# A change to a kernel

A Trainium2 kernel in raw Bass. Each change is traced through the code before it is run; then its result is given, and at the end why.

## The inputs

From the reference program:

~~~python
D_MODEL = 1024
BATCH = 1
SEQ = 512
DEPTH = 1
D_MIX = D_MODEL
D_HG = D_MIX // 2
HG_HEAD_DIM = 128
HG_HEADS = D_HG // HG_HEAD_DIM
D_RG = D_MIX - D_HG
RG_BLOCKS = 8
RG_BLOCK_DIM = D_RG // RG_BLOCKS
RG_CONV_W = 4
RG_CONV_LEFT = RG_CONV_W // 2
RG_C = 8.0
D_FF = 2816
CHUNK = 64
EPS = 1e-6
N_MOD = 9
IN_COLS = 5 * D_HG + 2 * D_RG
kernel_name = "hymba_hgrn2_rglru_macaron_adaln"
~~~

The reference program's inputs, by name, type and shape:

~~~text
x: float32 [1, 512, 1024]
c: float32 [1, 1024]
w_ada: float32 [1, 1024, 9216]
b_ada: float32 [1, 9216]
ffn1_norm: float32 [1, 1024]
ffn1_w1: float32 [1, 1024, 2816]
ffn1_w3: float32 [1, 1024, 2816]
ffn1_w2: float32 [1, 2816, 1024]
mix_norm: float32 [1, 1024]
w_in: float32 [1, 1024, 3584]
hg_lb_fwd: float32 [2, 512]
hg_lb_bwd: float32 [2, 512]
hg_out_norm: float32 [1, 128]
rg_conv_w: float32 [1, 4, 512]
rg_conv_b: float32 [1, 512]
rg_wa_fwd: float32 [1, 8, 64, 64]
rg_ba_fwd: float32 [1, 512]
rg_wx_fwd: float32 [1, 8, 64, 64]
rg_bx_fwd: float32 [1, 512]
rg_lam_fwd: float32 [1, 512]
rg_wa_bwd: float32 [1, 8, 64, 64]
rg_ba_bwd: float32 [1, 512]
rg_wx_bwd: float32 [1, 8, 64, 64]
rg_bx_bwd: float32 [1, 512]
rg_lam_bwd: float32 [1, 512]
w_out: float32 [1, 1024, 1024]
ffn2_norm: float32 [1, 1024]
ffn2_w1: float32 [1, 1024, 2816]
ffn2_w3: float32 [1, 1024, 2816]
ffn2_w2: float32 [1, 2816, 1024]
final_norm: float32 [1024]
~~~

## The kernel

This version passes the check below. Parts that the changes do not touch are left out, as marked.

~~~python
from contextlib import ExitStack
import numpy as np
import concourse.bass as bass
from concourse import mybir
F32 = mybir.dt.float32
F32R = mybir.dt.float32r
U8 = mybir.dt.uint8
ALU = mybir.AluOpType
# ... lines 9 to 14 stand in the diff
KF = FF // P
TC = T // P
HEADS = 4
RT = 4
# ... lines 19 to 21 left out
HALF_UNITS = KF // 2
PAIR_UNITS = HALF_UNITS - 4
LEVELS = (64, 32, 16, 8, 4, 2, 1)
U_FFN1 = 0
U_MIX = U_FFN1 + 3 * KF
N_Z = 28
U_OUT = U_MIX + N_Z
U_FFN2 = U_OUT + 8
# ... lines 30 to 36 left out
OUT_BLOCKS = ([(k, o) for k in range(6) for o in range(4)] + [(k, o) for k in range(5) for o in (4, 5)]
              + [(k, o) for k in (6, 7) for o in range(4)] + [(k, o) for k in (5, 6, 7) for o in (4, 5)]
              + [(k, o) for o in (6, 7) for k in range(KD)])
Z_COLUMN = {"q": 0, "f": 512, "b": 1024, "v": 1536, "g": 2048, "rx": 2560, "gate": 3072}
BLOCKS = 4
COLUMNS = 32
# ... lines 43 to 51 left out
def build(nc, xt, wu, wada, c_rows, vecs_in, bd_in, consts_in, out):
    with ExitStack() as ctx:
        place = [nc.sbuf_base + (-nc.sbuf_base) % 64]
        def at(name, shape, dt, offset):
            n = int(np.prod(shape[1:])) * (1 if dt == U8 else 4)
            return nc.alloc_sbuf_tensor_at(name, shape, dt, offset=offset), offset + (n + 63) // 64 * 64
# ... lines 58 to 60 left out
        def sem(name):
            return ctx.enter_context(nc.semaphore(name))
        x = sb("x", [P, KD, T])
        h_at = place[0]
        hhi = sb("hhi", [P, KD, T], F32R)
        hlo = sb("hlo", [P, KD, T], F32R)
# ... lines 67 to 70 left out
        ident = sb("ident", [P, P])
        ones = sb("ones", [P, P])
        epst = sb("epst", [P, 1])
        cs32 = sb("cs32", [P, KD, COLUMNS])
        mods = sb("mods", [P, N_MOD * KD])
        scale = sb("scale", [P, 3 * KD])
        gates = sb("gates", [P, 3 * KD])
        rms = sb("rms", [P, TC])
        rinv = sb("rinv", [P, TC])
        tmp = sb("tmp", [P, 2, T])
# ... lines 81 to 85 left out
        arena = place[0]
# ... lines 87 to 94 left out
        sq, off = at("sq", [P, 4, T], F32, off)
        silu_sb, off = at("silu_sb", [P, T], F32, off)
        g32, off = at("g32", [P, T], F32, off)
        sq0, _ = at("sq0", [P, KD, T], F32, off)
        ada, off = at("ada", [P, 4, D], F32, off)
        rows, _ = at("rows", [P, 2, T], F32, off)
# ... lines 101 to 107 stand in the diff
        vn, off = at("vn", [P, TC, T], F32, off)
        pt, off = at("pt", [P, TC * TC, P], F32, off)
# ... lines 110 to 125 left out
        hr, _ = at("hr", [P, RT, T], F32, off - RT * (T + 4) * 4)
        gg, _ = at("gg", [P, RT, T], F32, off)
        ra, off = at("ra", [P, RT, T], F32, off)
        on, _ = at("on", [P, HEADS, T], F32, off)
# ... lines 130 to 134 left out
        psum = ctx.enter_context(nc.psum_tensor("psum", [P, 8, T], F32))
        bank = [psum[:, b, :] for b in range(8)]
        def modq(q):
            return bank[6][:, 4 + 4 * q:8 + 4 * q]
# ... lines 139 to 147 stand in the diff
        rows_done, rows_copied, rows_added = sem("rows_done"), sem("rows_copied"), sem("rows_added")
        block_summed, block_ready, cs32_zero = sem("block_summed"), sem("block_ready"), sem("cs32_zero")
        extra_loaded = [sem(f"extra_loaded{i}") for i in range(2)]
        ada_loaded = [sem(f"ada_loaded{i}") for i in range(4)]
        raw_loaded = [sem(f"raw_loaded{i}") for i in range(2)]
        hi_done, lo_done, unit_used = sem("hi_done"), sem("lo_done"), sem("unit_used")
        ones_set, cs_done, small_done = sem("ones_set"), sem("cs_done"), sem("small_done")
        ada_added, mod_ready = sem("ada_added"), sem("mod_ready")
        cols_ready = sem("cols_ready")
        c_loaded, csr_done = sem("c_loaded"), sem("csr_done")
        sq_done, sq_added, sq_used = sem("sq_done"), sem("sq_added"), sem("sq_used")
        rms_done, rinv_done = sem("rms_done"), sem("rinv_done")
        rb_done, htmp_done = sem("rb_done"), sem("htmp_done")
# ... lines 161 to 166 stand in the diff
        conv_step, xc_ready = sem("conv_step"), sem("xc_ready")
        gates_summed, gate_evac, tanh_done, a_done = sem("gates_summed"), sem("gate_evac"), sem("tanh_done"), sem("a_done")
        a2_done, one_a2, root_done = sem("a2_done"), sem("one_a2"), sem("root_done")
        rg_step, rg_scanned = sem("rg_step"), sem("rg_scanned")
        clamped, k_done, ln_done = sem("clamped"), sem("k_done"), sem("ln_done")
# ... lines 172 to 177 left out
        on_step, on_done, yrg_done, yhi_done, y_ready = (sem("on_step"), sem("on_done"), sem("yrg_done"),
                                                         sem("yhi_done"), sem("y_ready"))
        def vec(name, i=0, n=1):
            return vecs[:, VEC[name] + i:VEC[name] + i + n]
        def mod(name, i=0, n=1):
            m = MODS.index(name) * KD + i
            return mods[:, m:m + n]
        SHIFT = ("sh1", "sh2", "sh3")
        STEPS = 4 + len(LEVELS)
# ... lines 187 to 205 left out
        def _(sp_):
# ... lines 207 to 212 left out
            for q in range(BLOCKS):
# ... lines 214 to 217 left out
                if q < 2:
                    for u in range(2):
                        sp_.dma_start((raw, raw2)[q][:, u, :], wu[2 * q + u]
                                      ).then_inc((raw_loaded, extra_loaded)[q][u], 16)
            with sp_.Fori(2, N_UNITS // 2) as j:
                for s in range(2):
# ... lines 224 to 247 stand in the diff
            for k in range(8):
                if k >= 4:
# ... lines 250 to 254 left out
                    pool.dma_start(ada[:, k % 4, :], wada[bass.ds(8 * j + k, 1)].rearrange("a p n -> p (a n)")
                                   ).then_inc(ada_loaded[k % 4], 16)
# ... lines 257 to 263 stand in the diff
            def square_a(dr, ct):
                gi = RT * dr + ct
# ... lines 266 to 277 left out
        def _(act):
            def hi(j, slot):
                act.wait_ge(raw_loaded[slot], 16 if isinstance(j, int) and j == 0 else 16 * j)
                if not (isinstance(j, int) and j == 0):
                    act.wait_ge(unit_used, 2 * j + (slot - 1))
                nc.scalar.activation(whi[:, slot, :], raw[:, slot, :], ACT.Copy).then_inc(hi_done, 1)
            def hi_u(u):
# ... lines 285 to 296 stand in the diff
            def hi_extra(slot):
                act.wait_ge(extra_loaded[slot], 16)
                nc.scalar.activation(whi2[:, slot, :], raw2[:, slot, :], ACT.Copy).then_inc(hi_done, 1)
            def first_h(d):
                act.wait_ge(block_ready, 2 * (d // 2) + 1)
                act.wait_ge(htmp_done, d + 1)
                nc.scalar.activation(hhi[:, d, :], tmp[:, d % 2, :], ACT.Identity, bias=mod("sh1", d)).then_inc(hhi_done, 1)
            def rows_copy(q):
                act.wait_ge(rows_done, 2 * q + 1)
# ... lines 306 to 316 stand in the diff
                nc.scalar.activation(whi[:, slot, :], raw[:, slot, :], ACT.Copy).then_inc(hi_done, 1)
            def up_step(n, f, fp, i):
                j = (U_FFN1, U_FFN2)[n] // 2 + 2 * i + fp
                is_early = isinstance(f, int) and KF * n + f < 2
# ... lines 321 to 345 left out
            def ffn_down(n):
                norm = (1, 3)[n]
                u0 = (U_FFN1, U_FFN2)[n] + 2 * KF
# ... lines 349 to 353 left out
                for half in range(2):
                    u = u0 + HALF_UNITS * half
                    hi_u(u + 2)
                    if half:
                        for d in range(4):
                            square(norm, d)
                    with act.Fori(0, (PAIR_UNITS if half else HALF_UNITS - 1) // 2) as i:
# ... lines 361 to 372 stand in the diff
            nc.scalar.preload_act_table(ACT.Sqrt)
            for d in range(KD):
# ... lines 375 to 381 stand in the diff
            first_h(1)
            rows_copy(1)
# ... lines 384 to 390 left out
            rows_copy(3)
            for d in range(6, 8):
# ... lines 393 to 399 stand in the diff
                return bank[m % 2]
            def z_post(m):
                what, i = Z_UNITS[m]
                hi_u(U_MIX + m + 2)
                if what == "v":
                    if i == 3:
                        act.wait_ge(unit_used, U_MIX + m + 1)
                        for c in range(TC):
                            nc.scalar.activation(vn[:, c, :], bank[2 + c], ACT.Copy, scale=0.5).then_inc(v_copied, 1)
                    return
                src = z_bank(m)
                if what == "rx":
                    nc.scalar.activation(rxp[:, i, 2:2 + T], src, ACT.Copy).then_inc(z_evac, 1)
                elif what == "g":
                    nc.scalar.activation(sg[:, i, :], src, ACT.Tanh, scale=0.5).then_inc(z_evac, 1)
                elif what == "gate":
                    act.wait_ge(rg_scanned, RT + i + 1)
                    nc.scalar.activation(gg[:, i, :], src, ACT.Copy).then_inc(z_evac, 1)
                else:
                    if what == "q" and i >= 2:
                        act.wait_ge(qk_done, 10 * (i - 1))
                        act.wait_ge(scored, STEPS * (i - 1))
                    slot = {"f": 0, "q": 1, "b": 2}[what]
                    nc.scalar.activation(w3[:, i % 2, slot, :], src, ACT.Tanh, scale=0.5).then_inc(z_evac, 1)
            def logs(h):
                if h:
                    act.wait_ge(cum_ready, 2 * h)
                for lane in range(2):
                    c = 4 * lane + h
                    act.wait_ge(clamped, 2 * h + lane + 1)
                    nc.scalar.activation(lg[:, 517 * lane:517 * lane + T], w3[:, h % 2, 2 * lane, :], ACT.Ln,
                                         bias=lbm[:, c:c + 1], scale=omh[:, c:c + 1]).then_inc(ln_done, 1)
# ... lines 432 to 512 left out
            def o_root(h):
                act.wait_ge(osum_done, h + 1)
                nc.scalar.activation(rms[:], sums(4), ACT.Sqrt, bias=epst[:],
                                     scale=1.0 / P).then_inc(orms_done, 1)
# ... lines 517 to 519 left out
            def y_upper(k):
                if k < RT:
                    act.wait_ge(yrg_done, k + 1)
                else:
                    act.wait_ge(on_done, k - 3)
# ... lines 525 to 531 stand in the diff
            for ct in range(1, RT):
                z_post(4 + ct)
# ... lines 534 to 607 left out
            y_upper(6)
# ... lines 609 to 621 stand in the diff
        def _(dve):
            def lo(j, slot):
                dve.wait_ge(hi_done, 2 * j + (slot + 1))
                nc.vector.tensor_tensor(wlo[:, slot, :], raw[:, slot, :], whi[:, slot, :],
                                        ALU.subtract).then_inc(lo_done, 1)
            def lo_u(u):
                if u < N_UNITS:
                    lo(u // 2, u % 2)
# ... lines 630 to 673 left out
            def lower_extra(slot):
                dve.wait_ge(hi_done, 3 + slot)
                nc.vector.tensor_tensor(wlo2[:, slot, :], raw2[:, slot, :], whi2[:, slot, :], ALU.subtract
                                        ).then_inc(lo_done, 1)
# ... lines 678 to 696 stand in the diff
                after_first = not (isinstance(f, int) and KF * n + f == 0)
                if after_first:
                    lo(j + 1, 0)
                for k in ks[0:2]:
# ... lines 701 to 714 left out
            def update(n, d, src):
                if n == 1:
                    dve.wait_ge(unit_used, U_OUT + max(OUT_BLOCKS.index((KD - 1, d)) // 8 + 1, 5 + (d > 1)))
                else:
                    dve.wait_ge(unit_used, (U_FFN1, U_FFN2)[n // 2] + 2 * KF + HALF_UNITS
# ... lines 720 to 725 stand in the diff
                nc.vector.tensor_scalar(gates[:, KD * n:KD * n + KD], mod(g, 0, KD), (0.5, 1.0, 0.5)[n], None,
                                        ALU.mult).then_inc(cols_ready, 1)
                if sc:
                    nc.vector.scalar_tensor_tensor(scale[:, KD * (n + 1):KD * (n + 2)], mod(sc, 0, KD), 1.0,
                                                   vec(f"norm{n + 1}", 0, KD), ALU.add, ALU.mult).then_inc(cols_ready, 1)
            def ffn_down(n):
                branch, u0 = (0, 2)[n], (U_FFN1, U_FFN2)[n] + 2 * KF
                columns(branch)
                dve.wait_ge(cols_ready, (2, 5)[n])
                for half in range(2):
# ... lines 736 to 739 left out
                    if half:
                        for d in range(4):
                            update(branch, d, bank[4 + d])
                    with dve.Fori(0, (PAIR_UNITS if half else HALF_UNITS - 1) // 2) as i:
# ... lines 744 to 755 stand in the diff
            dve.wait_ge(vecs_loaded, 32)
# ... lines 757 to 823 left out
            with dve.Fori(8, KF // 2) as i:
# ... lines 825 to 831 stand in the diff
            conv = [0]
# ... lines 833 to 868 left out
            def z_post(m):
                what, i = Z_UNITS[m]
                lo_u(U_MIX + m + 2)
                if what in "qg":
                    dst = w3[:, i % 2, 1, :] if what == "q" else sg[:, i, :]
                    dve.wait_ge(z_evac, EVACS[m])
                    nc.vector.scalar_tensor_tensor(dst, dst, 1.0, bank[m % 2], ALU.add, ALU.mult).then_inc(zq_done, 1)
                if what in "fb":
                    t = w3[:, i % 2, 2 * "fb".index(what), :]
                    dve.wait_ge(z_evac, EVACS[m])
                    nc.vector.tensor_scalar(t, t, TANH_MIN, None, ALU.max).then_inc(clamped, 1)
# ... lines 880 to 963 left out
            def y_lower(k):
# ... lines 965 to 971 stand in the diff
                convolve(m - 2)
            dve.wait_ge(mix_loaded, 48)
            nc.vector.tensor_copy(masks[:].rearrange("p a t -> p (a t)"), mask_f).then_inc(masks_set, 1)
            z_post(6)
# ... lines 976 to 1071 left out
            rms_inverse(3, orms_done, orinv_done)
            o_norm(3)
            lo_u(U_OUT + 5)
# ... lines 1075 to 1097 stand in the diff
                a, b = up[:, slot, col:col + P], low[:, slot, col:col + P]
                nc.tensor.matmul(dst, a, rhi, start=start, stop=False)
                nc.tensor.matmul(dst, a, rlo, start=False, stop=False)
                return nc.tensor.matmul(dst, b, rhi, start=False, stop=stop)
# ... lines 1102 to 1118 stand in the diff
                    if not (isinstance(f, int) and f < 2) or n:
                        pe.wait_ge((silu_done, gate_prod)[s], f + (KF * n - 1))
                    for k in range(KD):
                        ins = three(bank[2 * s + fp], s, k * P, hhi[:, k, :], hlo[:, k, :], k == 0, k == KD - 1)
                    ins.then_inc(unit_used, 1)
            def down_unit(half, slot, rhs, first, last, wait_for):
                wait_for()
                for t in range(2):
# ... lines 1127 to 1133 stand in the diff
            def ffn_down(n):
                u0 = (U_FFN1, U_FFN2)[n] + 2 * KF
                for half in range(2):
                    u = u0 + HALF_UNITS * half
                    def wait_for(u=u, half=half):
                        pe.wait_ge(lo_done, u + 1)
                        if half == 0:
                            pe.wait_ge(glo_done, KF * n + 2)
                            pe.wait_ge(mod_ready, N_MOD - 2)
# ... lines 1143 to 1149 stand in the diff
                                pe.wait_ge(lo_done, 2 * i + (v + 1))
                                if half == 0:
                                    pe.wait_ge(glo_done, 4 * i + (KF * n + 4 + 2 * s))
                            down_unit(half, v % 2, rhs_of(4 * i + (2 + 2 * s)), False, False, wait_in)
                    if half == 0:
                        for s in range(2):
                            v = u + HALF_UNITS - 2 + s
                            def wait_last(v=v, s=s):
# ... lines 1158 to 1194 stand in the diff
                                           start=True, stop=True)
                return ins
            def norm_rb(n):
                pe.wait_ge(rinv_done, n + 1)
                spread_roots(rb(n)).then_inc(rb_done, 1)
            pe.wait_ge(vecs_loaded, 32)
            pe.wait_ge(ones_set, 2)
            def block_rows(q, r):
# ... lines 1203 to 1205 left out
                for g in range(4):
                    k = 4 * r + g
                    pe.wait_ge(first_loaded[4 * q + k // 2], 16)
                    at_ = slice(COLUMNS * g, COLUMNS * g + COLUMNS)
# ... lines 1210 to 1267 left out
                first_unit(u, range(6, 8))
            with pe.Fori(1, KF // 2) as i:
# ... lines 1270 to 1290 stand in the diff
                        ins = nc.tensor.matmul(dst, hlo[:, k, cc], a, start=False, stop=(k == KD - 1))
                else:
                    if part == 0 and m >= 4:
                        pe.wait_ge(z_evac, EVACS[m - 2])
                        if Z_UNITS[m - 2] in QG_COUNT:
# ... lines 1296 to 1304 stand in the diff
                z_half(m, 1)
            def gate_sums(dr, ct):
                gi = RT * dr + ct
                pe.wait_ge(xc_ready, ct + 1)
                pe.wait_ge(mix_loaded, 48)
                if gi:
                    pe.wait_ge(gate_evac, 2 * (gi - (dr and ct > 0)))
                if dr:
                    pe.wait_ge(v_copied, 2)
                for w in range(2):
                    ins = nc.tensor.matmul(bank[gate_bank(dr, ct) + w], bd[:, 2 * dr + w, ct, :], xc[:, ct, :],
                                           start=True, stop=True)
                ins.then_inc(gates_summed, 1)
            def scores(h, s):
# ... lines 1319 to 1323 left out
                dst = bank[4 + (STEPS * h + s) % 2]
# ... lines 1325 to 1369 left out
            def out_blocks(first, behind):
                for n in range(first, behind):
                    k, o = OUT_BLOCKS[n]
                    u = U_OUT + n // 8
                    if n % 8 == 0:
                        pe.wait_ge(lo_done, u + 1)
                    if n == 0:
                        pe.wait_ge(z_evac, EVACS[-1])
# ... lines 1378 to 1391 stand in the diff
            for r in range(HEADS):
# ... lines 1393 to 1415 left out
            pv(3)
            out_blocks(24, 26)
# ... lines 1418 to 1434 stand in the diff
    return b[k, o].reshape(-1, 8, P, P).transpose(0, 2, 1, 3).reshape(-1, P, UNIT)
def _col_units(w):
# ... lines 1437 to 1492 left out
~~~

## The check

Each version is built for the chip and then run in the instruction-level simulator with its race detector on. The run must end, and the outputs must be finite and agree with the reference within bounds. A version can fail by a data race, a semaphore race, a deadlock, NaN or inf, wrong values, a read of memory that it has not written, or a refusal by the build. The simulator fills memory that was never written with NaN and refuses most reads of bytes that still belong to an earlier tile.

## Change 1, to the kernel above

~~~diff
--- before.py
+++ after.py
@@ -9,6 +9,7 @@
 ACT = mybir.ActivationFunctionType
 P = 128
 T = 512
+HT = T // 2
 D = 1024
 FF = 2816
 KD = D // P
@@ -101,7 +102,7 @@
         off += 4 * D
         csr, off = at("csr", [P, D], F32, off)
         modt, off = at("modt", [P, KD], F32, off)
-        outt, _ = at("outt", [P, KD, T], F32, arena)
+        outt, _ = at("outt", [P, KD, T], F32, h_at)
         yhi, _ = at("yhi", [P, KD, T], F32R, h_at)
         ylo, _ = at("ylo", [P, KD, T], F32R, h_at + KD * T * 4)
         off = arena
@@ -139,9 +140,31 @@
         def of_block(t, q):
             return t[:, 0:2 * KD].rearrange("p (m d) -> p m d", m=2)[:, :, 2 * q:2 * q + 2]
         def sums(n):
-            return bank[(6, 6, 0, 6, 7)[n]][:, 0:TC]
+            return bank[6 if n == 0 else 7][:, 0:TC]
         def rb(n):
-            return bank[(7, 7, 1, 7, 7)[n]]
+            return bank[7]
+        def cols(hf):
+            return slice(hf * HT, hf * HT + HT)
+        def half_sums(n, hf):
+            return bank[((6, 7), (0, 3), (6, 7))[n - 1][hf]][:, 0:2]
+        def half_rb(n, hf):
+            return bank[((0, 1), (1, 4), (0, 1))[n - 1][hf]][:, 0:HT]
+        def half_out(n, d, hf):
+            return bank[((4, 5), (6, 7), (4, 5))[n - 1][hf]][:, (d - 6) * HT:(d - 5) * HT]
+        def squares_at(n):
+            return KD + 10 * (n - 1)
+        def added_at(n):
+            return 4 + 3 * (n - 1)
+        def used_at(n):
+            return 3 + 4 * (n - 1)
+        def roots_at(n):
+            return 1 + 2 * (n - 1)
+        def x_at(n, d, hf=0):
+            return 10 * (n - 1) + d + 1 + 2 * hf
+        def tile_at(n, d, hf):
+            if n == 1:
+                return KD + (d + 5 if d >= 4 else d + 1 + 4 * hf)
+            return KD + 12 + d + 1 + KD * hf
         vecs_loaded, mix_loaded = sem("vecs_loaded"), sem("mix_loaded")
         x_loaded = [sem(f"x_loaded{i}") for i in range(4)]
         first_loaded = [sem(f"first_loaded{i}") for i in range(4 * BLOCKS)]
@@ -161,6 +184,7 @@
         hhi_done, hlo_done = sem("hhi_done"), sem("hlo_done")
         zq_done, gelu_done = sem("zq_done"), sem("gelu_done")
         silu_done, gate_prod, ghi_done, glo_done = sem("silu_done"), sem("gate_prod"), sem("ghi_done"), sem("glo_done")
+        half_done, x_part = sem("half_done"), sem("x_part")
         x_ready, out_ready, stored = sem("x_ready"), sem("out_ready"), sem("stored")
         masks_set = sem("masks_set")
         v_copied, z_evac, rxp_zero = sem("v_copied"), sem("z_evac"), sem("rxp_zero")
@@ -224,24 +248,22 @@
                     sp_.wait_ge(lo_done, 2 * j + (s - 1))
                     sp_.dma_start(raw[:, s, :], wu[bass.ds(2 * j + s, 1)].rearrange("a p n -> p (a n)")
                                   ).then_inc(raw_loaded[s], 16)
-            for d in range(KD):
-                sp_.wait_ge(out_ready, d + 1)
-                sp_.dma_start(out[d * P:(d + 1) * P, :], outt[:, d, :]).then_inc(stored, 16)
-            sp_.wait_ge(stored, 16 * KD)
+            for hf in range(2):
+                for d in range(KD):
+                    sp_.wait_ge(out_ready, KD * hf + d + 1)
+                    sp_.dma_start(out[d * P:(d + 1) * P, cols(hf)], outt[:, d, cols(hf)]).then_inc(stored, 16)
+            sp_.wait_ge(stored, 16 * 2 * KD)
         @block.gpsimd
         def _(pool):
             def add_squares(n, part):
                 if part == 0:
-                    pool.wait_ge(sq_done, KD * n + 4)
+                    pool.wait_ge(sq_done, squares_at(n) + 4)
                     nc.gpsimd.tensor_tensor(sq[:, 0:2, :], sq[:, 0:2, :], sq[:, 2:4, :], ALU.add).then_inc(sq_added, 1)
-                    pool.wait_ge(sq_added, 4 * n + 1)
+                    pool.wait_ge(sq_added, added_at(n) + 1)
                     nc.gpsimd.tensor_tensor(sq[:, 0, :], sq[:, 0, :], sq[:, 1, :], ALU.add).then_inc(sq_added, 1)
                 else:
-                    pool.wait_ge(sq_done, KD * n + 6)
+                    pool.wait_ge(sq_done, squares_at(n) + 6)
                     nc.gpsimd.tensor_tensor(sq[:, 0, :], sq[:, 0, :], sq[:, 1, :], ALU.add).then_inc(sq_added, 1)
-                    pool.wait_ge(sq_done, KD * n + 7)
-                    pool.wait_ge(sq_added, 4 * n + 3)
-                    nc.gpsimd.tensor_tensor(sq[:, 0, :], sq[:, 0, :], sq[:, 2, :], ALU.add).then_inc(sq_added, 1)
             pool.wait_ge(sq_used, 3)
             pool.wait_ge(first_loaded[-1], 16)
             pool.dma_start(csr[:], c_rows).then_inc(c_loaded, 16)
@@ -257,7 +279,7 @@
             add_squares(1, 0)
             add_squares(1, 1)
             pool.wait_ge(unit_used, U_MIX)
-            pool.wait_ge(sq_used, 3 * 2)
+            pool.wait_ge(sq_used, used_at(2))
             pool.dma_start(bd[:], bd_in).then_inc(mix_loaded, 16)
             pool.dma_start(mask_f, consts_in[:, P + T:P + T + 7 * P]).then_inc(mix_loaded, 16)
             pool.dma_start(resets[:], consts_in[:, P:P + T]).then_inc(mix_loaded, 16)
@@ -285,12 +307,19 @@
                 if u < N_UNITS:
                     hi(u // 2, u % 2)
             def square(n, d):
-                act.wait_ge(x_ready, KD * (n - 1) + d + 1)
-                act.wait_ge(sq_used, 3 * n + (d >= 4))
+                act.wait_ge(x_ready, x_at(n, d))
+                act.wait_ge(sq_used, used_at(n) + (d >= 4))
                 nc.scalar.activation(sq[:, d % 4, :], x[:, d, :], ACT.Square).then_inc(sq_done, 1)
-            def root(n):
-                act.wait_ge(sq_used, 3 * (n + 1))
-                nc.scalar.activation(rms[:], sums(n), ACT.Sqrt, bias=epst[:], scale=1.0 / D).then_inc(rms_done, 1)
+            def square_half(n, d, hf):
+                act.wait_ge(x_ready, x_at(n, d, hf))
+                nc.scalar.activation(sq[:, d % 4, cols(hf)], x[:, d, cols(hf)], ACT.Square).then_inc(sq_done, 1)
+            def root_half(n, hf):
+                act.wait_ge(sq_used, used_at(n) + 3 + hf)
+                nc.scalar.activation(rms[:, 2 * hf:2 * hf + 2], half_sums(n, hf), ACT.Sqrt, bias=epst[:],
+                                     scale=1.0 / D).then_inc(rms_done, 1)
+            def first_root():
+                act.wait_ge(sq_used, 3)
+                nc.scalar.activation(rms[:], sums(0), ACT.Sqrt, bias=epst[:], scale=1.0 / D).then_inc(rms_done, 1)
             def first_square(d):
                 act.wait_ge(x_loaded[d // 2], 16)
                 nc.scalar.activation(sq0[:, d, :], x[:, d, :], ACT.Square).then_inc(sq_done, 1)
@@ -306,11 +335,34 @@
                 if q >= 2:
                     act.wait_ge(block_summed, q - 1)
                 nc.scalar.activation(rows[:, q % 2, :], bank[4], ACT.Copy).then_inc(rows_copied, 1)
-            def h_upper(n):
-                for d in range(KD):
-                    act.wait_ge(htmp_done, KD * n + d + 1)
-                    nc.scalar.activation(hhi[:, d, :], tmp[:, d % 2, :], ACT.Identity,
-                                         bias=mod(SHIFT[n], d)).then_inc(hhi_done, 1)
+            def h_upper(n, d, hf):
+                act.wait_ge(htmp_done, tile_at(n, d, hf))
+                at_ = slice(0, T) if n == 1 and d >= 4 else cols(hf)
+                nc.scalar.activation(hhi[:, d, at_], tmp[:, d % 2, at_], ACT.Identity,
+                                     bias=mod(SHIFT[n], d)).then_inc(hhi_done, 1)
+            def turn(n, u):
+                for d in (6, 7):
+                    square_half(n, d, 0)
+                root_half(n, 0)
+                if n < 3:
+                    hi_u(u)
+                square_half(n, 6, 1)
+                if n < 3:
+                    for d in range(3):
+                        h_upper(n, d, 0)
+                square_half(n, 7, 1)
+                if n < 3:
+                    h_upper(n, 3, 0)
+                    hi_u(u + 1)
+                root_half(n, 1)
+                if n == 2:
+                    for d in range(4, KD):
+                        h_upper(n, d, 0)
+                if n < 3:
+                    for d in range(KD):
+                        h_upper(n, d, 1)
+                        if n == 1 and d == 4:
+                            hi_u(u + 2)
             def hi_second(slot):
                 act.wait_ge(raw_loaded[slot], 32)
                 act.wait_ge(unit_used, slot + 1)
@@ -361,12 +413,10 @@
                         for s in range(2):
                             v = u + 3 + s
                             hi(i + v // 2, v % 2)
-                for d in range(4, KD):
-                    if d < 7:
-                        hi_u(u + PAIR_UNITS + d - 2)
+                for d in (4, 5):
+                    hi_u(u + PAIR_UNITS + d - 2)
                     square(norm, d)
-                root(norm)
-                hi_u(u + HALF_UNITS + 1)
+                turn(norm, u + HALF_UNITS)
             act.wait_ge(vecs_loaded, 32)
             act.wait_ge(cs32_zero, 1)
             nc.scalar.activation(cs32[:, :, 0], vec("c", 0, 8), ACT.Silu).then_inc(cs_done, 1)
@@ -375,7 +425,7 @@
                 first_square(d)
             act.wait_ge(ones_set, 2)
             rows_copy(0)
-            root(0)
+            first_root()
             hi(0, 0)
             hi(0, 1)
             first_h(0)
@@ -393,7 +443,6 @@
                 first_h(d)
             ffn_up(0)
             ffn_down(0)
-            h_upper(1)
             zi = {u: m for m, u in enumerate(Z_UNITS)}
             def z_bank(m):
                 act.wait_ge(unit_used, U_MIX + m + 1)
@@ -525,7 +574,7 @@
                 act.wait_ge(unit_used, U_OUT)
                 src = hr[:, k, :] if k < RT else on[:, k - RT, :]
                 nc.scalar.activation(yhi[:, k, :], src, ACT.Copy).then_inc(yhi_done, 1)
-            for m in range(5):
+            for m in range(1, 5):
                 z_post(m)
             act.wait_ge(small_done, 2)
             gate_post(0, 0)
@@ -609,13 +658,11 @@
             o_root(3)
             hi_u(U_OUT + 5)
             y_upper(7)
-            for d in range(KD):
-                if d in (0, 2, 4):
+            for d in range(6):
+                if d in (0, 2):
                     hi_u(U_OUT + 6 + d // 2)
                 square(2, d)
-            root(2)
-            hi_u(U_OUT + 9)
-            h_upper(2)
+            turn(2, U_OUT + 8)
             ffn_up(1)
             ffn_down(1)
         @block.vector
@@ -678,19 +725,58 @@
             def rms_inverse(n, done, r_done):
                 dve.wait_ge(done, n + 1)
                 nc.vector.reciprocal(rinv[:], rms[:]).then_inc(r_done, 1)
-            def h_split(n):
-                dve.wait_ge(rb_done, n + 1)
-                dve.wait_ge(cols_ready, 2 * n)
+            def inverse_half(n, hf):
+                dve.wait_ge(rms_done, roots_at(n) + hf + 1)
+                nc.vector.reciprocal(rinv[:, 2 * hf:2 * hf + 2], rms[:, 2 * hf:2 * hf + 2]).then_inc(rinv_done, 1)
+            def h_scaled(n, d, hf):
+                if d == 0:
+                    dve.wait_ge(rb_done, roots_at(n) + hf + 1)
+                    dve.wait_ge(cols_ready, 2 * n)
+                if d >= 2:
+                    dve.wait_ge(hlo_done, tile_at(n, d - 2, 1 if n == 1 and d >= 4 else hf))
+                by = scale[:, KD * n + d:KD * n + d + 1]
+                if n == 1 and d >= 4:
+                    two = [t.rearrange("p (h t) -> p h t", h=2) for t in (tmp[:, d % 2, :], x[:, d, :])]
+                    nc.vector.scalar_tensor_tensor(two[0], two[1], by, psum[:, 0:2, 0:HT], ALU.mult, ALU.mult
+                                                   ).then_inc(htmp_done, 1)
+                else:
+                    nc.vector.scalar_tensor_tensor(tmp[:, d % 2, cols(hf)], x[:, d, cols(hf)], by, half_rb(n, hf), ALU.mult,
+                                                   ALU.mult).then_inc(htmp_done, 1)
+            def h_lower(n, d, hf):
+                dve.wait_ge(hhi_done, tile_at(n, d, hf))
+                at_ = slice(0, T) if n == 1 and d >= 4 else cols(hf)
+                nc.vector.scalar_tensor_tensor(hlo[:, d, at_], tmp[:, d % 2, at_], mod(SHIFT[n], d), hhi[:, d, at_], ALU.add,
+                                               ALU.subtract).then_inc(hlo_done, 1)
+            def turn(n, branch, u):
+                update_half(branch, 6, 0)
+                update_half(branch, 7, 0)
+                inverse_half(n, 0)
+                update_half(branch, 6, 1)
+                h_scaled(n, 0, 0)
+                h_scaled(n, 1, 0)
+                lo_u(u)
+                h_lower(n, 0, 0)
+                h_scaled(n, 2, 0)
+                h_lower(n, 1, 0)
+                update_half(branch, 7, 1)
+                h_scaled(n, 3, 0)
+                h_lower(n, 2, 0)
+                h_lower(n, 3, 0)
+                inverse_half(n, 1)
+                lo_u(u + 1)
+                if n == 2:
+                    for d in range(4, KD + 1):
+                        if d < KD:
+                            h_scaled(n, d, 0)
+                        if d > 4:
+                            h_lower(n, d - 1, 0)
                 for d in range(KD + 1):
+                    if n == 1 and d == 6:
+                        lo_u(u + 2)
                     if d < KD:
-                        if d >= 2:
-                            dve.wait_ge(hlo_done, KD * n + d - 1)
-                        nc.vector.scalar_tensor_tensor(tmp[:, d % 2, :], x[:, d, :], scale[:, KD * n + d:KD * n + d + 1],
-                                                       rb(n), ALU.mult, ALU.mult).then_inc(htmp_done, 1)
+                        h_scaled(n, d, 1)
                     if d:
-                        dve.wait_ge(hhi_done, KD * n + d)
-                        nc.vector.scalar_tensor_tensor(hlo[:, d - 1, :], tmp[:, (d - 1) % 2, :], mod(SHIFT[n], d - 1),
-                                                       hhi[:, d - 1, :], ALU.add, ALU.subtract).then_inc(hlo_done, 1)
+                        h_lower(n, d - 1, 1)
             def up_step(n, f, fp, i, mod_j=None):
                 j = (U_FFN1, U_FFN2)[n] // 2 + 2 * i + fp
                 ks = range(4 * fp, 4 * fp + 4) if mod_j is not None else ()
@@ -720,6 +806,21 @@
                                 + (0 if d < 4 else PAIR_UNITS + d - 3))
                 nc.vector.scalar_tensor_tensor(x[:, d, :], src, gates[:, KD * n + d:KD * n + d + 1], x[:, d, :],
                                                ALU.mult, ALU.add).then_inc(x_ready, 1)
+            def update_part(n, d):
+                dve.wait_ge(unit_used, (U_FFN1, U_FFN2)[n // 2] + 2 * KF + HALF_UNITS + PAIR_UNITS)
+                nc.vector.scalar_tensor_tensor(x[:, d, :], bank[d - 4], gates[:, KD * n + d:KD * n + d + 1], x[:, d, :],
+                                               ALU.mult, ALU.add).then_inc(x_part, 1)
+            def update_half(n, d, hf):
+                if hf == 0:
+                    dve.wait_ge(half_done, 2 * n + d - 5)
+                elif n == 1:
+                    dve.wait_ge(unit_used, U_OUT + d + 1)
+                else:
+                    dve.wait_ge(unit_used, (U_FFN1, U_FFN2)[n // 2] + 2 * KF + HALF_UNITS + PAIR_UNITS + d - 3)
+                if n != 1:
+                    dve.wait_ge(x_part, n + d - 5)
+                nc.vector.scalar_tensor_tensor(x[:, d, cols(hf)], half_out(n + 1, d, hf), gates[:, KD * n + d:KD * n + d + 1],
+                                               x[:, d, cols(hf)], ALU.mult, ALU.add).then_inc(x_ready, 1)
             def columns(n):
                 g, sc = ("g1", "g2", "g3")[n], ("sc2", "sc3")[n] if n < 2 else None
                 dve.wait_ge(mod_ready, N_MOD - 2)
@@ -744,12 +845,13 @@
                         for s in range(2):
                             v = u + 3 + s
                             lo(i + v // 2, v % 2)
-                for d in range(4, KD):
-                    if d < 7:
-                        lo_u(u + PAIR_UNITS + d - 2)
+                update_part(branch, 6)
+                update_part(branch, 7)
+                for d in (4, 5):
+                    lo_u(u + PAIR_UNITS + d - 2)
                     update(branch, d, bank[d - 4])
-                rms_inverse((1, 3)[n], rms_done, rinv_done)
-                lo_u(u + HALF_UNITS + 1)
+                if n == 0:
+                    turn(1, 0, u + HALF_UNITS)
             nc.vector.memset(ones[:], 1.0).then_inc(ones_set, 1)
             nc.vector.memset(epst[:], EPS).then_inc(ones_set, 1)
             nc.vector.memset(cs32[:], 0.0).then_inc(cs32_zero, 1)
@@ -825,7 +927,6 @@
                 for fp in range(2):
                     up_step(0, 2 * i + fp, fp, i)
             ffn_down(0)
-            h_split(1)
             zi = {u: m for m, u in enumerate(Z_UNITS)}
             nc.vector.memset(rxp[:, :, 0:2], 0.0).then_inc(rxp_zero, 1)
             nc.vector.memset(rxp[:, :, 2 + T:4 + T], 0.0).then_inc(rxp_zero, 1)
@@ -965,7 +1066,6 @@
                 dve.wait_ge(yhi_done, k + 1)
                 src = hr[:, k, :] if k < RT else on[:, k - RT, :]
                 nc.vector.tensor_tensor(ylo[:, k, :], src, yhi[:, k, :], ALU.subtract).then_inc(y_ready, 1)
-            z_post(0)
             z_post(1)
             for m in range(2, 6):
                 z_post(m)
@@ -1075,23 +1175,34 @@
             y_lower(7)
             columns(1)
             dve.wait_ge(cols_ready, 4)
-            for d in range(KD):
-                if d in (0, 4, 7):
-                    lo_u(U_OUT + (6 if d == 0 else 7 if d == 4 else 8))
+            for d in range(6):
+                if d in (0, 4):
+                    lo_u(U_OUT + 6 + d // 4)
                 update(1, d, bank[d])
-            rms_inverse(2, rms_done, rinv_done)
-            lo_u(U_OUT + 9)
-            h_split(2)
+            turn(2, 1, U_OUT + 8)
             for fp in range(2):
                 up_step(1, fp, fp, 0)
             with dve.Fori(1, KF // 2) as i:
                 for fp in range(2):
                     up_step(1, 2 * i + fp, fp, i)
             ffn_down(1)
-            dve.wait_ge(rb_done, 4)
+            def final(d, hf):
+                if d == 0:
+                    dve.wait_ge(rb_done, roots_at(3) + hf + 1)
+                nc.vector.scalar_tensor_tensor(outt[:, d, cols(hf)], x[:, d, cols(hf)], vec("norm3", d), half_rb(3, hf),
+                                               ALU.mult, ALU.mult).then_inc(out_ready, 1)
+            update_half(2, 6, 0)
+            update_half(2, 7, 0)
+            inverse_half(3, 0)
+            update_half(2, 6, 1)
+            for d in range(6):
+                final(d, 0)
+            update_half(2, 7, 1)
+            final(6, 0)
+            final(7, 0)
+            inverse_half(3, 1)
             for d in range(KD):
-                nc.vector.scalar_tensor_tensor(outt[:, d, :], x[:, d, :], vec("norm3", d), rb(3), ALU.mult,
-                                               ALU.mult).then_inc(out_ready, 1)
+                final(d, 1)
         @block.tensor
         def _(pe):
             def three(dst, slot, col, rhi, rlo, start, stop, up=whi, low=wlo):
@@ -1102,17 +1213,23 @@
             def up_step(n, f, fp, i):
                 j = (U_FFN1, U_FFN2)[n] // 2 + 2 * i + fp
                 if isinstance(f, int) and f == 0:
-                    for t in range(KD + 2):
-                        for s, k in ((0, t), (1, t - 2)):
-                            if not 0 <= k < KD:
-                                continue
-                            if k == 0:
-                                pe.wait_ge(lo_done, 2 * j + 1 + s)
-                            if s == 0:
-                                pe.wait_ge(hlo_done, KD * (0, 2)[n] + k + 1)
-                            ins = three(bank[2 * s], s, k * P, hhi[:, k, :], hlo[:, k, :], k == 0, k == KD - 1)
-                            if k == KD - 1:
-                                ins.then_inc(unit_used, 1)
+                    for hf in range(2):
+                        for t in range(KD + 2):
+                            for s, k in ((0, t), (1, t - 2)):
+                                if not 0 <= k < KD:
+                                    continue
+                                if k == 0:
+                                    pe.wait_ge(lo_done, 2 * j + 1 + s)
+                                if s == 0:
+                                    pe.wait_ge(hlo_done, tile_at(2, k, hf))
+                                ins = three(bank[2 * s][:, cols(hf)], s, k * P, hhi[:, k, cols(hf)], hlo[:, k, cols(hf)],
+                                            k == 0, k == KD - 1)
+                                if hf and k == KD - 1:
+                                    ins.then_inc(unit_used, 1)
+                            if hf == 0 and t == 2:
+                                half_sums_of(2, 1)
+                            if hf == 0 and t == 5:
+                                half_rb_of(2, 1)
                     return
                 for s in range(2):
                     pe.wait_ge(lo_done, 2 * j + (s + 1))
@@ -1127,7 +1244,7 @@
                     rhi, rlo = rhs(t)
                     for d in range(4):
                         ins = three(bank[(4, 0)[half] + d], slot, (4 * t + d) * P, rhi, rlo, first and t == 0,
-                                    last and t == 1)
+                                    last and t == 1 and (half == 0 or d >= 2))
                 ins.then_inc(unit_used, 1)
             def rhs_of(k):
                 return lambda t: tuple(g[:, bass.ds(k + t, 1), :].rearrange("p a t -> p (a t)") for g in (ghi, glo))
@@ -1143,7 +1260,7 @@
                         else:
                             pe.wait_ge(glo_done, KF * n + KF)
                     down_unit(half, u % 2, rhs_of(0), True, False, wait_for)
-                    with pe.Fori(0, (PAIR_UNITS - 1 if half else HALF_UNITS - 3) // 2) as i:
+                    with pe.Fori(0, (PAIR_UNITS - 3 if half else HALF_UNITS - 3) // 2) as i:
                         for s in range(2):
                             v = u + 1 + s
                             def wait_in(v=v, s=s, half=half):
@@ -1158,37 +1275,63 @@
                                 pe.wait_ge(lo_done, v + 1)
                                 pe.wait_ge(glo_done, KF * n + KF - 2 + 2 * s)
                             down_unit(0, v % 2, rhs_of(KF - 4 + 2 * s), False, s == 1, wait_last)
-                norm_sums((1, 3)[n], 0)
-                for d in range(4):
-                    v = u0 + HALF_UNITS + PAIR_UNITS + d
-                    pe.wait_ge(lo_done, v + 1)
+                for s in range(2):
+                    v = u0 + HALF_UNITS + PAIR_UNITS - 2 + s
+                    def wait_pair(v=v):
+                        pe.wait_ge(lo_done, v + 1)
+                    down_unit(1, v % 2, rhs_of(2 * PAIR_UNITS - 4 + 2 * s), False, s == 1, wait_pair)
+                norm = (1, 3)[n]
+                norm_sums(norm, 0)
+                def unit_of(d):
+                    return u0 + HALF_UNITS + PAIR_UNITS + d - 4
+                def last_blocks(d, hf, ks):
+                    v = unit_of(d)
+                    for k in ks:
+                        rhi, rlo = (r[:, cols(hf)] for r in rhs_of(KF - 8 + k)(0))
+                        ins = three(half_out(norm, d, hf), v % 2, k * P, rhi, rlo, k == 0, k == 7)
+                    return ins
+                for d in (4, 5):
+                    pe.wait_ge(lo_done, unit_of(d) + 1)
                     for k in range(8):
                         rhi, rlo = rhs_of(KF - 8 + k)(0)
-                        ins = three(bank[d], v % 2, k * P, rhi, rlo, False, k == 7)
+                        ins = three(bank[d - 4], unit_of(d) % 2, k * P, rhi, rlo, False, k == 7)
                     ins.then_inc(unit_used, 1)
+                for d in (6, 7):
+                    pe.wait_ge(lo_done, unit_of(d) + 1)
+                    last_blocks(d, 0, range(8)).then_inc(half_done, 1)
+                    if d == 6:
+                        norm_sums(norm, 1)
+                last_blocks(6, 1, range(4))
+                half_sums_of(norm, 0)
+                last_blocks(6, 1, range(4, 8)).then_inc(unit_used, 1)
+                last_blocks(7, 1, range(2))
+                half_rb_of(norm, 0)
+                last_blocks(7, 1, range(2, 8)).then_inc(unit_used, 1)
             def norm_sums(n, part):
-                if part == 0 and n:
-                    pe.wait_ge(x_ready, KD * (n - 1) + 4)
-                if part < 2:
-                    pe.wait_ge(sq_added, 4 * n + 2 + 2 * part)
-                else:
-                    pe.wait_ge(sq_done, KD * n + 8)
-                slot = (0, 0, 3)[part]
+                if part == 0:
+                    pe.wait_ge(x_ready, x_at(n, 3))
+                pe.wait_ge(sq_added, added_at(n) + 2 + part)
                 for c in range(TC):
-                    ins = nc.tensor.matmul(sums(n)[:, c:c + 1], sq[:, slot, c * P:(c + 1) * P], ones[:, 0:1],
-                                           start=(part == 0 and c == 0), stop=(part == 2), skip_group_check=True)
+                    ins = nc.tensor.matmul(half_sums(n, c // 2)[:, c % 2:c % 2 + 1], sq[:, 0, c * P:(c + 1) * P], ones[:, 0:1],
+                                           start=(part == 0 and c % 2 == 0), stop=False, skip_group_check=True)
                 ins.then_inc(sq_used, 1)
+            def half_sums_of(n, hf):
+                pe.wait_ge(sq_done, squares_at(n) + 8 + 2 * hf)
+                for slot in (2, 3):
+                    for c in (2 * hf, 2 * hf + 1):
+                        ins = nc.tensor.matmul(half_sums(n, hf)[:, c % 2:c % 2 + 1], sq[:, slot, c * P:(c + 1) * P], ones[:, 0:1],
+                                               start=False, stop=(slot == 3), skip_group_check=True)
+                ins.then_inc(sq_used, 1)
+            def half_rb_of(n, hf):
+                pe.wait_ge(rinv_done, roots_at(n) + hf + 1)
+                for c in range(2):
+                    i = 2 * hf + c
+                    ins = nc.tensor.matmul(half_rb(n, hf)[:, c * P:(c + 1) * P], rinv[:, i:i + 1].broadcast_to([P, P]), ident[:],
+                                           start=True, stop=True)
+                ins.then_inc(rb_done, 1)
             def keep_busy(b, n):
                 for _ in range(n):
                     nc.tensor.matmul(bank[b][:, 0:P], ident[:], ones[:], start=True, stop=True)
-            def norm_turn(n, b):
-                norm_sums(n, 1)
-                keep_busy(b, 3)
-                norm_sums(n, 2)
-                keep_busy(b, 5)
-                norm_rb(n)
-                if n < 3:
-                    keep_busy(b, 11)
             def spread_roots(dst):
                 for c in range(TC):
                     ins = nc.tensor.matmul(dst[:, c * P:(c + 1) * P], rinv[:, c:c + 1].broadcast_to([P, P]), ident[:],
@@ -1270,21 +1413,17 @@
                 for fp in range(2):
                     up_step(0, 2 * i + fp, fp, i)
             ffn_down(0)
-            norm_turn(1, 5)
             zi = {u: m for m, u in enumerate(Z_UNITS)}
-            def z_half(m, part):
+            def z_half(m, part, hf=0):
                 u = U_MIX + m
                 what, i = Z_UNITS[m]
                 if part == 0:
                     pe.wait_ge(lo_done, u + 1)
                 if what == "v":
                     k = 2 * i + part
-                    if i == 0:
-                        pe.wait_ge(hlo_done, KD + k + 1)
-                    elif part == 0:
-                        pe.wait_ge(hlo_done, KD + 2 * i + 2)
+                    pe.wait_ge(hlo_done, tile_at(1, k, hf))
                     a, b = (w[:, u % 2, part * T:(part + 1) * T] for w in (whi, wlo))
-                    for c in range(TC):
+                    for c in range(TC) if i >= 2 else (2 * hf, 2 * hf + 1):
                         dst, cc = bank[2 + c], slice(c * P, (c + 1) * P)
                         nc.tensor.matmul(dst, hhi[:, k, cc], a, start=(k == 0), stop=False)
                         nc.tensor.matmul(dst, hhi[:, k, cc], b, start=False, stop=False)
@@ -1296,9 +1435,9 @@
                             pe.wait_ge(zq_done, QG_COUNT[Z_UNITS[m - 2]])
                     for k in range(4 * part, 4 * part + 4):
                         if m == 2:
-                            pe.wait_ge(hlo_done, KD + k + 1)
+                            pe.wait_ge(hlo_done, tile_at(1, k, 1))
                         ins = three(bank[m % 2], u % 2, k * P, hhi[:, k, :], hlo[:, k, :], k == 0, k == KD - 1)
-                if part == 1:
+                if part == 1 and (m >= 2 or hf):
                     ins.then_inc(unit_used, 1)
             def z_unit(m):
                 z_half(m, 0)
@@ -1378,14 +1517,19 @@
                         pe.wait_ge(gate_evac, 16)
                     if n == OUT_BLOCKS.index((0, 4)):
                         evac_wait(pe, 3, STEPS - 1)
-                    if n == OUT_BLOCKS.index((0, 6)):
-                        pe.wait_ge(on_done, HEADS)
                     if o == 0:
                         pe.wait_ge(y_ready, k + 1)
                     ins = three(bank[o], u % 2, n % 8 * P, yhi[:, k, :], ylo[:, k, :], k == 0, k == KD - 1)
                     if n % 8 == 7:
                         ins.then_inc(unit_used, 1)
-            for m in range(13):
+            z_half(0, 0)
+            half_sums_of(1, 1)
+            z_half(0, 1)
+            half_rb_of(1, 1)
+            for m, hf in ((1, 0), (0, 1), (1, 1)):
+                for part in range(2):
+                    z_half(m, part, hf)
+            for m in range(2, 13):
                 z_unit(m)
                 if 4 <= m < 8:
                     gate_sums(0, m - 4)
@@ -1418,17 +1562,33 @@
             o_sums(3)
             out_blocks(26, 28)
             o_rb(3)
-            out_blocks(28, 58)
+            out_blocks(28, 48)
+            pe.wait_ge(on_done, HEADS)
+            def last_blocks(o, hf, ks):
+                for k in ks:
+                    ins = three(half_out(2, o, hf), o % 2, k * P, yhi[:, k, cols(hf)], ylo[:, k, cols(hf)], k == 0, k == KD - 1)
+                return ins
+            for o in (6, 7):
+                pe.wait_ge(lo_done, U_OUT + o + 1)
+                last_blocks(o, 0, range(KD)).then_inc(half_done, 1)
             norm_sums(2, 0)
-            out_blocks(58, 64)
-            norm_turn(2, 2)
+            norm_sums(2, 1)
+            last_blocks(6, 1, range(4))
+            half_sums_of(2, 0)
+            last_blocks(6, 1, range(4, KD)).then_inc(unit_used, 1)
+            last_blocks(7, 1, range(2))
+            half_rb_of(2, 0)
+            last_blocks(7, 1, range(2, KD)).then_inc(unit_used, 1)
             for fp in range(2):
                 up_step(1, fp, fp, 0)
             with pe.Fori(1, KF // 2) as i:
                 for fp in range(2):
                     up_step(1, 2 * i + fp, fp, i)
             ffn_down(1)
-            norm_turn(3, 5)
+            keep_busy(3, 4)
+            half_sums_of(3, 1)
+            keep_busy(3, 4)
+            half_rb_of(3, 1)
 def _block_units(w, blocks):
     b = w.reshape(-1, P, KD, P).transpose(0, 2, 1, 3)
     k, o = (np.array(v) for v in zip(*blocks))
~~~

### Trace

1. The hunks in order.
- `HT` = 256 is added.
- `outt` moves from `arena` to `h_at`.
- `sums` and `rb` shrink. `half_sums`, `half_rb` and `half_out` get PSUM banks per norm, and the count helpers `squares_at` to `tile_at` appear.
- Semaphores `half_done` and `x_part` are added.
- Sync stores 16 half tiles.
- Pool loses one add per norm.
- ACT gains `square_half`, `root_half`, `h_upper(n, d, hf)` and `turn`. `z_post(0)` goes.
- DVE gains `inverse_half`, `h_scaled`, `h_lower`, `turn`, `update_part`, `update_half` and `final`.
- PE splits the last units of `ffn_down`, the output projection, the first FFN2 units and z units 0 and 1 into column halves.

2. Do the new counts agree?
- Per norm `x_ready` gets 6 full updates and 4 halves, 10 in all. `x_at(1,6,0)` = 7, `x_at(1,7,0)` = 8, `x_at(1,6,1)` = 9, `x_at(1,7,1)` = 10, matching the DVE order.
- `sq_done` gets 6 + 4 = 10. `half_sums_of` waits for `squares_at + 8`, then `+ 10`.
- `sq_added` gets 3 per norm, and `added_at` steps by 3 from the 4 that the old `4 * n` implied.
- `sq_used` gets 2 + 2 = 4, and `root_half` waits for +3 and +4.
The counts agree.

3. Are the down units all consumed? KF = 22, HALF_UNITS = 11, PAIR_UNITS = 7. In half 1, unit 0 runs first, the loop makes (7-3)//2 = 2 trips for units 1 to 4, and `wait_pair` handles 5 and 6 with rhs indices 10 and 12. Units 7 to 10 serve d = 4 to 7. Banks 2 and 3 stop at unit 6, `update_part` adds them to x, and `half_out` supplies the rest. This closes.

4. Can `turn(1, ...)` deadlock? PE needs `sq_done` 16 for `half_sums_of(1,0)`. It comes from `square_half` after `update_half(0,6,0)` and `(0,7,0)`, which need only `half_done` 1 and 2. `half_rb_of(1,0)` needs `inverse_half(1,0)`, which needs that sum. `half_sums_of(1,1)` comes after `z_half(0,0)`, which needs `lo_u(U_MIX)` and tiles 9 and 10, all issued before DVE's `inverse_half(1,1)`. No cycle appears.

5. Does `outt` at `h_at` overwrite live `hhi`? Its last readers are the FFN2 up units. `final` follows `update_half(2, ...)`, which waits on later PE work. The store waits for `out_ready` 8*hf + d + 1. Closed.

6. Is bank 4 safe around `half_out`? For norm 1, `half_out(1,6,0)` is bank 4 columns 0:256 and `half_out(1,7,0)` is bank 4 columns 256:512. PE runs `last_blocks(d, 0, range(8)).then_inc(half_done, 1)` for d = 6, then does `norm_sums(norm, 1)` and starts d = 7. DVE's `update_half(0, 6, 0)` waits for `half_done` 2*0+6-5 = 1, so it may read bank 4 while PE writes d = 7 there. Nothing holds PE back until that read ends. The Trainium skill's PSUM page says a TensorE write and a VectorE read in the same bank and quadrant collide even at disjoint columns. `norm_sums` only waits for `sq_added` and may already be satisfied or not. This is an unordered bank access.

7. Where do `half_rb(1, ·)` values live, and who next writes there? `half_rb(1,0)` is bank 0 and `half_rb(1,1)` bank 1. For n = 1 and d >= 4, `h_scaled` reads `psum[:, 0:2, 0:HT]`, so both banks are read until `h_scaled(1, 7, 1)`. The following z phase writes `bank[m % 2]` for non-v units. The `if m == 2:` test sits in the non-v branch, and DVE's `convolve(m - 2)` loop starts at m = 2, so unit 2 writes bank 0.

8. What gates unit 2? In `z_half(2, 0)` the waits are `lo_done` >= U_MIX + 3 and, for k = 0, `hlo_done` >= `tile_at(1, 0, 1)` = 8 + 0 + 1 + 4 = 13. The clause `m >= 4` does not apply. Earlier, `z_half(1, 1, 1)` with k = 3 required `tile_at(1, 3, 1)` = 16. So k = 0 to 3 need no more than 16 tiles.

9. DVE side by hand, in the last loop of `turn(1, 0, U_MIX)`:
- d = 4: `h_scaled(4)`, `h_lower(3)` gives `hlo_done` 16.
- d = 5: `h_scaled(5)`, `h_lower(4)` gives 17.
- d = 6: `lo_u(u + 2)` raises `lo_done` to U_MIX + 3, then `h_scaled(6)` reads banks 0 and 1, then `h_lower(5)`.
- d = 7: `h_scaled(7)` reads banks 0 and 1 again.

10. Could something else hold PE until `h_scaled(7)` is done? The k = 4 wait is 17 and the k = 7 wait is 20, but those come after the k = 0 matmul with `start=True` into bank 0. `z_unit` shows only the two `z_half` calls. ACT's `hi_u(u + 2)` after `h_upper(1, 4, 1)` precedes the lowering and adds no bound. When `lo_done` reaches U_MIX + 3, PE is free to overwrite bank 0 columns 0:512, while DVE's next instructions read bank 0 columns 0:256. The bytes overlap and no semaphore orders them. Before the change `rb(1)` was bank 7, out of unit 2's way.

11. Norm 2: `half_rb(2, ·)` uses banks 1 and 4, and the first FFN2 units write banks 0 and 2, so that turn has no like overlap. At the end, `keep_busy(3, 4)` writes bank 3 after `half_rb_of(3,0)` waited on `rinv_done`, later than `update_part(2, 7)` on DVE. That closes.

12. Weighing: counts, slots and progress hold. The overlap of unit 2's k = 0 to 3 matmuls on bank 0 with `h_scaled(1, 6, 1)` and `(1, 7, 1)` is unordered on every schedule, and the bank 4 sharing of step 6 is a conflict of the same kind met earlier. Wrong values could result, but the detector should name the access first. The forecast is a data race in PSUM.

Verdict before the run: it fails with a data race (chance of passing: 6 in 100).

### Result

The version failed with a data race.

~~~text
PsumBankConflict: PSUM bank conflict (core 0): PE WRITE(psum) and the earlier DVE READ(psum) both use PSUM bank 4, partitions 0-31, and nothing orders them: the earlier instruction is DVE instruction #310 and engine PE is only synchronized with DVE instructions through #309.
Prior Instruction I-1865 : DVE TensorScalarPtr wait:S[x_part]>=1 out=[dt.float32@x_49_set+3072:[[4096, 128], [1, 256]]] in=[dt.float32@psum_set+2048:[[4096, 128], [1, 256]], dt.float32@gates_62_set+6:[[24, 128], [1, 1]], dt.float32@x_49_set+3072:[[4096, 128], [1, 256]]] op0=AluOpType.mult reverse0=False op1=AluOpType.add reverse1=False apply_transpose=False is_tensor_scalar_addr=False is_scalar_tensor_tensor=True is_tensor_tensor_scan=False negate_second_output=False  update:S[x_ready]++1
Current Instruction I-3743 :  PE Matmult wait:S[lo_done]>=66 out=[dt.float32@psum_set+2304:[[4096, 128], [1, 256]]] in=[dt.float32r@ghi_71_set+7168:[[11264, 128], [1, 256]], dt.float32r@whi_53_set+1024:[[2048, 128], [1, 128]]] start_tensor_calc=True stop_tensor_calc=False tile_size=(128, 128) tile_position=(0, 0) 
~~~

## Trying a fix

Step 6: DVE #310 is `update_half(0, 6, 0)`; I-3743 starts `last_blocks(7, 0, ...)` at `lo_done` 66. Bank 5 and norm 2's banks 6 and 7 repeat it; `update_half` must await both groups. Step 10 also needs `htmp_done`; at `t == 2`, `lo_done` 104 awaits the later `half_sums_of(2, 1)`.

~~~diff
--- before.py
+++ after.py
@@ -813,9 +813,9 @@
             def update_half(n, d, hf):
                 if hf == 0:
-                    dve.wait_ge(half_done, 2 * n + d - 5)
+                    dve.wait_ge(half_done, 2 * n + 2)
                 elif n == 1:
-                    dve.wait_ge(unit_used, U_OUT + d + 1)
+                    dve.wait_ge(unit_used, U_OUT + 8)
                 else:
-                    dve.wait_ge(unit_used, (U_FFN1, U_FFN2)[n // 2] + 2 * KF + HALF_UNITS + PAIR_UNITS + d - 3)
+                    dve.wait_ge(unit_used, (U_FFN1, U_FFN2)[n // 2] + 2 * KF + HALF_UNITS + PAIR_UNITS + 4)
                 if n != 1:
                     dve.wait_ge(x_part, n + d - 5)
@@ -1227,5 +1227,5 @@
                                 if hf and k == KD - 1:
                                     ins.then_inc(unit_used, 1)
-                            if hf == 0 and t == 2:
+                            if hf == 0 and t == 1:
                                 half_sums_of(2, 1)
                             if hf == 0 and t == 5:
@@ -1436,4 +1436,6 @@
                     for k in range(4 * part, 4 * part + 4):
                         if m == 2:
+                            if k == 0:
+                                pe.wait_ge(htmp_done, tile_at(1, KD - 1, 1))
                             pe.wait_ge(hlo_done, tile_at(1, k, 1))
                         ins = three(bank[m % 2], u % 2, k * P, hhi[:, k, :], hlo[:, k, :], k == 0, k == KD - 1)
~~~

Each read of a shared output bank now follows both halves' last matmuls, and PE needs no result of those reads to finish them. Unit 2 waits for `htmp_done` 20, after the last read of banks 0 and 1. At `t == 1`, `square_half(2, 7, 1)` depends only on tiles 0 and 1, so the sum precedes the wait for 104. No count changes. Lines left out and a further hidden bank conflict remain the risk. Chance of passing: 77 in 100.

The patched version passed the check.

The patched version passes; it was not run on a chip. It cures the bank conflict and keeps the halves, but gives up the overlap of tile 6's update with tile 7's matmuls of the same half. No run tested the `htmp_done` wait, which rests on the left-out `Z_UNITS`, or the `t == 1` line alone. "both halves' last matmuls" should be both tiles' of one half. "depends only on tiles 0 and 1" omits `h_upper(2, 2, 0)`, ahead on ACT.

## Why change 1 failed

The message and the Trainium skill's PSUM page give the rule: a bank conflict even at disjoint columns. Before the change, each d had its own bank. That page measured errors and wrong data, so a chip can show both if the accesses overlap in time (not run).

By the printed waits there was a deadlock too: a wait must not stand ahead of the work that its own increment needs.

The trace in hindsight. The forecast was right. Step 6 named the pair that the message prints, though step 12 put unit 2's overlap first.

Step 4 is loose in two places, and neither adds a cycle: `update_half(0, 6, 0)` and `(0, 7, 0)` also wait on `x_part`, and `z_half(0, 0)` covers one k of a v unit, so it waits for tile 9 and not for tile 10. It checks `turn` for norm 1 alone. In norm 2, PE waits at `t == 2` for `lo_u(u + 1)`, which DVE issues after `inverse_half(2, 1)`; that needs `half_sums_of(2, 1)`, which PE has not reached. So step 12's claim that progress holds is false. The failing run stopped before it could show this.

Step 11 is right about the banks of `half_rb`, but "so that turn has no like overlap" holds for those banks alone, and the turn is not free of conflicts: `half_out(2, 6, 0)` and `half_out(2, 7, 0)` are both bank 6, and nothing ordered PE's o = 7 after the read for o = 6.

Steps 7 to 10 name a second conflict, unit 2 in bank 0 against `h_scaled`. The printed waits support it, but `Z_UNITS` is left out and the run stopped earlier. The patched version adds a wait there, so its pass does not settle that doubt.

To carry over. When a change splits an accumulator into column halves, list the PSUM bank of every piece and, for each pair in one bank and one quadrant, find the wait that holds the next TensorE write and any VectorE or ScalarE access to the other piece apart; disjoint columns do not help. Then trace the progress of each norm's turn separately, since PE's order of waits differs between them.
